# A change to a kernel

A Trainium2 kernel in Tile. Each change is traced through the code before it is run; then its result is given, and at the end why.

## The inputs

From the reference program:

~~~python
D_MODEL = 1024
BATCH = 1
SEQ = 1024
DEPTH = 1
DEC_BATCH = 1
DEC_SEQ = 64
PAST_LEN = 512
CHUNK = 64
Q_BLOCK = 128
GLA_HEADS = 4
GLA_DK = D_MODEL // 2 // GLA_HEADS
GLA_DV = D_MODEL // GLA_HEADS
GLA_QK = GLA_HEADS * GLA_DK
GLA_V = GLA_HEADS * GLA_DV
GLA_GATE_RANK = 16
GLA_GATE_TEMP = 16.0
SB_HEADS = 8
SB_DH = D_MODEL // SB_HEADS
SB_W = SB_HEADS * SB_DH
D_FF = 2816
LN_EPS = 1e-5
DN_ALPHA = (2 * DEPTH) ** 0.25
DN_BETA = (8 * DEPTH) ** -0.25
SPLITS = (GLA_QK, GLA_QK, GLA_V, GLA_V, GLA_GATE_RANK, SB_W, SB_W, SB_W, D_MODEL, D_MODEL)
D_IN = sum(SPLITS)
SPLIT_POINTS = tuple(int(v) for v in np.cumsum(SPLITS)[:-1])
kernel_name = 'gla_stickbreaking_macaron_deepnorm_stream'
_drawn_inputs = setup_inputs
def setup_inputs(seed: int = 0) -> dict:
    key = jax.random.key(seed)
    ks = iter(jax.random.split(key, 32))
    def nrm(shape, scale):
        return jax.random.normal(next(ks), shape, jnp.float32) * scale
    L = DEPTH
    return {
        'x_prompt': nrm((BATCH, SEQ, D_MODEL), 1.0),
        'x_sample': nrm((DEC_BATCH, DEC_SEQ, D_MODEL), 1.0),
        'state_gla': nrm((L, DEC_BATCH, GLA_HEADS, GLA_DK, GLA_DV), 1.0),
        'cache_sb_k': nrm((L, DEC_BATCH, PAST_LEN, SB_HEADS, SB_DH), 1.0),
        'cache_sb_v': nrm((L, DEC_BATCH, PAST_LEN, SB_HEADS, SB_DH), 1.0),
        'ffn1_w_in': nrm((L, D_MODEL, 2 * D_FF), D_MODEL ** -0.5),
        'ffn1_w_out': nrm((L, D_FF, D_MODEL), D_FF ** -0.5 * DN_BETA),
        'ln1_g': 1.0 + nrm((L, D_MODEL), 0.02),
        'ln1_b': nrm((L, D_MODEL), 0.02),
        'w_in': nrm((L, D_MODEL, D_IN), D_MODEL ** -0.5),
        'w_gla_gate_up': nrm((L, GLA_GATE_RANK, GLA_QK), GLA_GATE_RANK ** -0.5),
        'b_gla_gate': nrm((L, GLA_QK), 0.1),
        'g_gla_norm': 1.0 + nrm((L, GLA_HEADS, GLA_DV), 0.02),
        'w_gla_o': nrm((L, GLA_V, D_MODEL), GLA_V ** -0.5),
        'w_sb_o': nrm((L, SB_W, D_MODEL), SB_W ** -0.5),
        'w_out': nrm((L, D_MODEL, D_MODEL), D_MODEL ** -0.5 * DN_BETA),
        'ln2_g': 1.0 + nrm((L, D_MODEL), 0.02),
        'ln2_b': nrm((L, D_MODEL), 0.02),
        'ffn2_w_in': nrm((L, D_MODEL, 2 * D_FF), D_MODEL ** -0.5),
        'ffn2_w_out': nrm((L, D_FF, D_MODEL), D_FF ** -0.5 * DN_BETA),
        'ln3_g': 1.0 + nrm((L, D_MODEL), 0.02),
        'ln3_b': nrm((L, D_MODEL), 0.02),
    }
def setup_inputs(seed=0):
    import zlib
    import numpy as np
    out = dict(_drawn_inputs(seed))
    spreads = {}
    factors = {'cache_sb_k': 98.4,
     'g_gla_norm': 70.292,
     'ln2_g': 2.814,
     'ln2_b': 2.841,
     'ln3_g': 25.734,
     'ln3_b': 23.91,
     'cache_sb_v': 6.162}
    for name, (base, spread) in spreads.items():
        noise = np.random.default_rng([zlib.crc32(name.encode()), seed]).standard_normal(out[name].shape)
        drawn = base * np.exp(spread * noise) if base else spread * noise
        out[name] = __import__('jax').numpy.asarray(drawn.astype(out[name].dtype))
    for name, factor in factors.items():
        out[name] = (out[name] * factor).astype(out[name].dtype)
    return out
~~~

## The kernel

This version passes the check below. Parts that the changes do not touch are left out, as marked.

~~~python
from contextlib import ExitStack
from itertools import chain
import numpy as np
import concourse.bacc as bacc
import concourse.bass as bass
import concourse.tile as tile
from concourse import mybir
from concourse._compat import with_exitstack
from concourse.bass_utils import run_bass_kernel_spmd
from concourse.masks import make_identity
F32 = mybir.dt.float32
F32R = mybir.dt.float32r
U8 = mybir.dt.uint8
AF = mybir.ActivationFunctionType
ALU = mybir.AluOpType
PSUM = bass.MemoryType.PSUM
DRAM = bass.MemoryType.DRAM
P = 128
D = 1024
KT = D // P
TP = 1024
TS = 64
T = TP + TS
PAST = 512
DFF = 2816
NH = DFF // P
ALPHA = 2.0 ** 0.25
# ... lines 28 to 33 stand in the diff
SBH = 8
C_GQ, C_GK, C_GV, C_GR, C_LR = 0, 512, 1024, 2048, 3072
C_SQ, C_SK, C_SV, C_GA, C_GB = 3088, 4112, 5136, 6160, 7184
QSCALE = 128.0 ** -0.5
INV_TEMP = 1.0 / 16.0
V_LN1G, V_LN1B, V_LN2G, V_LN2B, V_LN3G, V_LN3B, V_BG, V_GN = 0, 8, 16, 24, 32, 40, 48, 52
NV = 60
def f32(ap):
    return ap.bitcast(F32)
def weave(main, filler):
    due = 0.0
    for want in main:
        due += want
        while due > 0:
            got = next(filler, None)
            if got is None:
                due = 0.0
                break
            due -= got
def drain(gen, us=None):
    for got in gen:
        if us is not None:
            us -= got
            if us <= 0:
                return
def alternate(*gens):
    gens = list(gens)
    while gens:
        for g in list(gens):
            want = next(g, None)
            if want is None:
                gens.remove(g)
            else:
                yield want
def cost(n, w):
    return n * w / 2400.0
@with_exitstack
def tile_encoder_layer(
    ctx: ExitStack,
    tc: tile.TileContext,
    x, state, cache_k, cache_v, vecs, lnrows,
    f1_in, f1_out, w_in, w_up, w_ao, w_bo, w_o, f2_in, f2_out,
    y_out, k_out, v_out, gla_p, gla_s,
# ... lines 77 to 96 stand in the diff
    nc.gpsimd.memset(ones, 1.0 / D)
# ... lines 98 to 119 stand in the diff
        nc.sync.dma_start(out=wup[:16, :], in_=w_up)
        nc.sync.dma_start(out=wup[16:, :], in_=w_up)
        wlr = wp.tile([P, 1024], F32, name="raw", tag="raw", bufs=3)
        wlr = wlr[:, : KT * 16].rearrange("p (k m) -> p k m", m=16)
        nc.sync.dma_start(
            out=wlr, in_=w_in[:, C_LR : C_LR + 16].rearrange("(k p) m -> p k m", p=P)
        )
        nc.scalar.copy(wlr2[:, :, :16], wlr)
# ... lines 128 to 134 stand in the diff
        )
        nc.vector.tensor_copy(causal, mf)
        for a in atts:
            nc.vector.memset(a, 0.0)
    def wraw(src, r0, c0):
        raw = wp.tile([P, 1024], F32, name="raw", tag="raw", bufs=3)
        rv = raw.rearrange("p (k m) -> p k m", m=256)
        nc.sync.dma_start(
            out=rv,
            in_=src[r0 : r0 + 512, c0 : c0 + 256].rearrange("(k p) m -> p k m", p=P),
        )
        return rv
    def wslot():
        wh = wp.tile([P, 1024], F32R, name="wh", tag="wh", bufs=4)
        wl = wp.tile([P, 1024], F32R, name="wl", tag="wl", bufs=4)
        return wh, wl
    def wsplit(oh, ol, src):
        nc.scalar.copy(oh, src)
        nc.gpsimd.tensor_tensor(ol, src, f32(oh), op=ALU.subtract)
    def wpair(src, c0):
        raws = [wraw(src, 0, c0), wraw(src, 512, c0)]
        out = []
        for j in range(2):
            wh, wl = wslot()
            wh = wh.rearrange("p (k m) -> p k m", m=P)
            wl = wl.rearrange("p (k m) -> p k m", m=P)
            for h in range(2):
                ks = slice(4 * h, 4 * h + 4)
# ... lines 163 to 165 left out
    def wtile(src, c0):
        raw = wp.tile([P, 1024], F32, name="raw", tag="raw", bufs=3)
        rv = raw.rearrange("p (k m) -> p k m", m=P)
        nc.sync.dma_start(out=rv, in_=src[:, c0 : c0 + P].rearrange("(k p) m -> p k m", p=P))
        wh, wl = wslot()
        wh = wh.rearrange("p (k m) -> p k m", m=P)
        wl = wl.rearrange("p (k m) -> p k m", m=P)
        for ks in (slice(0, 4), slice(4, 8)):
            wsplit(wh[:, ks, :], wl[:, ks, :], rv[:, ks, :])
        return wh, wl
    def whalves(src, c0, r0s=(0, 512)):
        out = []
        for r0 in r0s:
            rv = wraw(src, r0, c0)
            wh, wl = wslot()
            wh = wh.rearrange("p (k m) -> p k m", m=256)
            wl = wl.rearrange("p (k m) -> p k m", m=256)
            wsplit(wh, wl, rv)
            out.append((wh, wl))
        return out
    def aslot(name, w):
        th = ap.tile([P, KT, 384], F32R, name=name + "h", tag=name + "h")
        tl = ap.tile([P, KT, 384], F32R, name=name + "l", tag=name + "l")
        return th[:, :, :w], tl[:, :, :w]
    def mm3(ps, wts, act, w):
        wh, wl = wts
        xh, xl = act
        for k in range(KT):
# ... lines 194 to 201 stand in the diff
                nc.tensor.matmul(ps[:, :w], ones, t, start=(i == 0), stop=(i == len(parts) - 1))
            return ps[:, :w]
        s, sp = tmp(w, "s"), tmp(w, "s")
        nc.vector.tensor_add(s, acc[:, 0, :], acc[:, 1, :])
        for m in range(2, 5):
            nc.vector.tensor_add(s, s, acc[:, m, :])
        nc.gpsimd.tensor_tensor(sp, acc[:, 5, :], acc[:, 6, :], op=ALU.add)
        nc.gpsimd.tensor_tensor(sp, sp, acc[:, 7, :], op=ALU.add)
        nc.vector.tensor_add(s, s, sp)
        yield waits[0]
        mean = stat([s])
        parts = []
        for m in range(KT):
            nc.vector.tensor_tensor(acc[:, m, :], acc[:, m, :], mean, op=ALU.subtract)
            sq = tmp(w, "s" if m in (0, 5) else "sq")
            nc.scalar.activation(sq, acc[:, m, :], AF.Square)
            if m in (0, 5):
                parts.append(sq)
            elif m < 5:
                nc.vector.tensor_add(parts[0], parts[0], sq)
            else:
                nc.gpsimd.tensor_tensor(parts[1], parts[1], sq, op=ALU.add)
        yield waits[1]
        nc.vector.tensor_add(parts[0], parts[0], parts[1])
        var = stat(parts[:1])
        rstd = tmp(w, "r")
        nc.scalar.activation(rstd, var, AF.Sqrt, bias=eps)
        nc.vector.reciprocal(rstd, rstd)
        for m in range(KT):
            nc.vector.scalar_tensor_tensor(
                acc[:, m, :], acc[:, m, :], vec(gi + m), rstd, op0=ALU.mult, op1=ALU.mult
            )
            nc.scalar.activation(acc[:, m, :], acc[:, m, :], AF.Identity, bias=vec(bi + m))
            emit(m)
    def norm_split(c, acc, gi, bi, out, waits, after=None):
        slots = []
        def emit(m):
            if not slots:
                slots.append(out())
            oh, ol = slots[0]
# ... lines 242 to 248 stand in the diff
                emit(m)
    def ffn(X, acc, w_i, w_u, hp, pf, staged):
        hid = {}
        def gate_up(wg, wu, j, cs):
            for c in cs:
                w = CHUNKS[c][1]
                psg = mmps()
                mm3(psg, wg, X[c], w)
                yield cost(24, w)
                psu = pf.tile([P, 512], F32, name="up", tag="up", bufs=4)
                mm3(psu, wu, X[c], w)
                sg = tmp(w, "sg")
                nc.scalar.activation(sg, psg[:, :w], AF.Silu)
                nc.vector.scalar_tensor_tensor(
                    sg, sg, 0.5, psu[:, :w], op0=ALU.mult, op1=ALU.mult
                )
                hh = hp.tile([P, w], F32R, name="hh", tag=f"hh{c}", bufs=5)
                hl = hp.tile([P, w], F32R, name="hl", tag=f"hl{c}", bufs=5)
                nc.scalar.copy(hh, sg)
                nc.vector.tensor_tensor(hl, sg, f32(hh), op=ALU.subtract)
                hid[j, c] = (hh, hl)
                yield cost(24, w)
# ... lines 271 to 277 left out
        def gate_up_tiles(js, cs):
            for j in js:
                load_tiles(j, cs)
                yield from gate_up(*pairs.pop((j, cs)), j, cs)
        flip = [0]
        def out_tiles(js, cs):
            n = len(js)
            from_parts = staged and js[0] == 0
            for mp in range(KT // 2):
                raw = wp.tile([P, 1024], F32, name="raw", tag="raw", bufs=3)
# ... lines 288 to 294 left out
                wh, wl = wslot()
                wh = wh.rearrange("p (k m) -> p k m", m=256)[:, :n, :]
                wl = wl.rearrange("p (k m) -> p k m", m=256)[:, :n, :]
# ... lines 298 to 304 left out
                        ps = mmps() if flip[0] else pf.tile([P, 512], F32, name="up", tag="up", bufs=4)
# ... lines 306 to 323 left out
        def first(stage):
            for c in ALLC:
                stage(c)
                if c == 0:
                    w0 = wtile(w_i, 0), wtile(w_i, DFF)
                if c == 1:
                    pairs[1, ALLC] = wtile(w_i, P), wtile(w_i, DFF + P)
                drain(gate_up(*w0, 0, (c,)))
        def middle(extra=lambda: None):
            drain(gate_up_tiles((4,), ALLC))
            for g in range(4):
                drain(out_tiles(tuple(range(4 * g, 4 * g + 4)), ALLC))
                if g < 3:
                    drain(gate_up_tiles(range(4 * g + 5, 4 * g + 9), ALLC))
            drain(gate_up_tiles((17,), ALLC))
            extra()
            drain(gate_up_tiles((18,), (0, 1)))
            drain(out_tiles((16, 17), ALLC))
            drain(gate_up_tiles((19, 20, 21), (0, 1)))
            drain(out_tiles((18, 19, 20, 21), (0, 1)))
        def last():
            load_tiles(18, (2,))
            return chain(gate_up_tiles((18, 19, 20, 21), (2,)), out_tiles((18, 19, 20, 21), (2,)))
        return first, gate_up_tiles, middle, last
    H = [None, None, None]
    def gate_tiles(c0, dst, pairs):
        wts = [wpair(w_in, c0 + pairs[0] * 256)]
        def run():
            for i, mp in enumerate(pairs):
                w2 = wts.pop() if i == 0 else wpair(w_in, c0 + mp * 256)
                for c, (t0, w) in reversed(list(enumerate(CHUNKS))):
                    for j in range(2):
# ... lines 356 to 361 left out
                        yield cost(24, w)
        return run()
    TT = [(t0 + i, min(P, w - i), c, i) for c, (t0, w) in enumerate(CHUNKS) for i in range(0, w, P)]
    def token_major(c0, evac, cs=ALLC):
        hv = whalves(w_in, c0)
        for ti, (t0, n, c, i) in enumerate(TT):
            if c not in cs:
                continue
            ps = mmps()
            hh, hl = H[c]
            for k in range(KT):
                wh, wl = hv[k // 4]
                wh, wl = wh[:, k % 4, :], wl[:, k % 4, :]
                a, b = hh[:, k, i : i + n], hl[:, k, i : i + n]
                nc.tensor.matmul(ps[:n, :256], a, wh, start=(k == 0), stop=False)
                nc.tensor.matmul(ps[:n, :256], b, wh, start=False, stop=False)
# ... lines 378 to 426 stand in the diff
        t0, w = CHUNKS[c]
        ps = mmps()
        hh, hl = H[c]
        for k in range(KT):
            nc.tensor.matmul(ps[:32, :w], wlr2[:, k, :], hh[:, k, :], start=(k == 0), stop=False)
            nc.tensor.matmul(ps[:16, :w], wlr2[:, k, :16], hl[:, k, :], start=False, stop=(k == KT - 1))
        nc.scalar.copy(glr[:, t0 : t0 + w], ps[:32, :w])
    def gtmp(w):
        t = gp0.tile([P, 384], F32, name="gt", tag="gt", bufs=5)
        return t[:, :w]
    def gla_gates(hd, c, el):
        t0, w = CHUNKS[c]
        n64 = w // C64
        bg = vec(V_BG + hd)
        ps = mmps()
        nc.tensor.matmul(
            ps[:, :w], wup[:, hd * P : (hd + 1) * P], glr[:, t0 : t0 + w], start=True, stop=True
# ... lines 444 to 470 left out
    def gla_tiles(pool):
        return dict(
            qs=pool.tile([P, T], F32, name="qs", tag="qs"),
            q2=pool.tile([P, TP // P, C64], F32, name="q2", tag="q2"),
            kk=pool.tile([P, 9, 3 * C64], F32, name="kk", tag="kk"),
            kdt=pool.tile([P, 9, P], F32, name="kdt", tag="kdt"),
            v=pool.tile([P, 9, 256], F32, name="v", tag="v"),
            sg=gp0.tile([P, 2, T], F32, name="sg", tag="sg"),
            el=pool.tile([P, 27, 1], F32, name="el", tag="el"),
        )
    def gla_v(hd, g, cs):
        def evac(ti, n, ps):
            nc.vector.tensor_copy(g["v"][:n, ti, :], ps[:n, :256])
        yield from token_major(C_GV + hd * 256, evac, cs)
    def gla_r(hd, g, cs):
        wr = wpair(w_in, C_GR + hd * 256)
        for i in range(2):
            for c in cs:
                t0, w = CHUNKS[c]
                ps = mmps()
                mm3(ps, wr[i], H[c], w)
                nc.scalar.activation(g["sg"][:, i, t0 : t0 + w], ps[:, :w], AF.Silu)
                yield cost(24, w)
    def gla_qk(hd, g, cs):
# ... lines 495 to 497 left out
        for ci, c in enumerate(cs):
# ... lines 499 to 501 left out
            n64, np = w // C64, w // P
            pr = slice(t0 // P, t0 // P + np)
            ev, od = slice(0, 2 * np, 2), slice(1, 2 * np, 2)
# ... lines 505 to 522 left out
            k, e, d, kk = c64(ps[:, :w]), c64(enb), c64(ed), g["kk"]
# ... lines 524 to 536 left out
            yield 0.6
            tr = stps()
            nfull = 0
            for i in range(0, w, P):
                n = min(P, w - i)
                nc.tensor.transpose(tr[:n, i : i + P], ed[:, i : i + n], ident)
                if n == P:
                    nfull += 1
                else:
                    nc.scalar.copy(g["kdt"][:n, (t0 + i) // P, :], tr[:n, i : i + P])
            nc.scalar.copy(
                g["kdt"][:, t0 // P : t0 // P + nfull, :],
                tr[:, : nfull * P].rearrange("p (c t) -> p c t", t=P),
            )
# ... lines 551 to 570 stand in the diff
    def gla_attend(hd, g, want):
        qs, q2, kk, kdt, v, sg, el = (g[k] for k in ("qs", "q2", "kk", "kdt", "v", "sg", "el"))
        S = [None]
        def scores(c, i):
            t0, w = CHUNKS[c]
            n = min(P, w - i)
            p = (t0 + i) // P
            if n < P:
# ... lines 579 to 581 left out
            nc.tensor.matmul(
                aps[:C64, :C64], kk[:, p, :C64], qs[:, t0 + i : t0 + i + C64], start=True, stop=True
            )
            if n == P:
                nc.tensor.matmul(aps[:, C64:P], kk[:, p, C64:], q2[:, p, :], start=True, stop=True)
            u = pg.tile([P, 512], F32, name="u", tag="u", bufs=2)[:, :256]
            nc.tensor.matmul(u, kdt[:n, p, :], v[:n, p, :], start=True, stop=True)
            att = atts[natt[0] % NATT]
# ... lines 590 to 615 left out
        def norm(c, oc):
            t0, w = CHUNKS[c]
            s0, s1 = tmp(w, "s"), tmp(w, "s")
# ... lines 619 to 622 left out
            st = stps()
# ... lines 624 to 636 left out
        pend = None
        cur = scores(*steps[0])
        yield want
        for si, (c, i) in enumerate(steps):
# ... lines 641 to 643 left out
            if pend is not None:
                next(pend, None)
                pend = None
# ... lines 647 to 655 left out
    for hd in range(GH):
# ... lines 657 to 663 left out
        drain(fill)
# ... lines 665 to 678 left out
        hi, lo = dst
        nc.scalar.copy(hi, ps)
        nc.vector.tensor_tensor(lo, ps, f32(hi), op=ALU.subtract)
# ... lines 682 to 684 left out
        for c, (t0, w) in enumerate(CHUNKS):
# ... lines 686 to 693 left out
        for c, (t0, w) in enumerate(CHUNKS):
# ... lines 695 to 714 left out
        for n0, n1 in zip(cuts, cuts[1:]):
# ... lines 716 to 722 left out
        for t, fill in ((kneg, 1.0), (w, 0.0)):
# ... lines 724 to 758 left out
        kc = wp.tile([P, 1024], F32, name="raw", tag="raw", bufs=3).rearrange("p (j n) -> p j n", n=PAST)
# ... lines 760 to 774 left out
        js = slice(j * P, (j + 1) * P)
# ... lines 776 to 784 left out
        for t0, n, c, i in TT + [(None,) * 4]:
# ... lines 786 to 806 left out
    drain(sb_qk(0, qk))
    drain(sb_v(0, v))
    for hd in range(SBH):
# ... lines 810 to 821 left out
        if hd in gates:
            fills.append(gate_tiles(*gates[hd]))
            total += 21.8 * len(gates[hd][2])
        fill = chain(*fills)
        weave(sb_attend(hd, *qk, v, cache, total / 20.0), fill)
        drain(fill)
# ... lines 828 to 833 left out
    acc = [None, None, None]
# ... lines 835 to 843 left out
        t0, w = CHUNKS[c]
        oh, ol = dst
        for k in range(0, KT, 2):
            raw = wp.tile([P, 1024], F32, name="raw", tag="raw", bufs=3)
# ... lines 848 to 854 left out
        for mp in range(KT // 2):
# ... lines 856 to 864 left out
        t0, w = CHUNKS[c]
# ... lines 866 to 902 left out
    def norm2(c, after=None):
        def out():
            H2[c] = slot(f"X{c}")(c)
            return H2[c]
        return norm_split(c, acc[c], V_LN2G, V_LN2B, out, WAITS[3 + c], after)
    load_a(0, slot_b)
    drain(bridge)
    load_a(1, slot("X2"))
    part = branch_a((0, 1))
    drain(part, 20.0)
    load_b(0)
    drain(part, 15.0)
    load_b(1)
    drain(part)
    drain(branch_b((0, 1), {0: slot_b, 1: slot("X2")}))
    part = project_out((0, 1))
    drain(part, 30.0)
    load_a(2, slot("X0"))
    drain(part)
    part = branch_a((2,))
    drain(part, 6.0)
    load_b(2)
    weave(norm2(0, part), part)
    part = branch_b((2,), {2: slot_b})
    weave(norm2(1), part)
    drain(part)
    drain(project_out((2,)))
    bp_close()
    hp, hp_close = open_pool("hp2")
    pf, pf_close = open_pool("pf2", space=PSUM)
    def y_slot(name):
        return ap.tile([P, KT * 384], F32, name="y" + name, tag=name)
    def norm3(c, gain, bias, rows):
        t0, w = CHUNKS[c]
        for j, i in enumerate(range(0, w, P)):
            n = min(P, w - i)
            ps = []
            for h in range(2):
                ps.append(pf.tile([P, 512], F32, name="up", tag="up", bufs=4))
# ... lines 942 to 945 left out
            st = tp.tile([P, 2, 6], F32, name="bn", tag="bn", bufs=2)
# ... lines 947 to 955 left out
            for h in range(2):
# ... lines 957 to 961 left out
                eng = nc.vector if c == 2 else nc.gpsimd
# ... lines 963 to 965 left out
    first, gate_up_tiles, middle, last = ffn(H2, acc, f2_in, f2_out, hp, pf, False)
    fill = gate_up_tiles((0, 1, 2, 3), (0, 1))
    weave(norm2(2), fill)
    drain(fill)
    drain(gate_up_tiles((0, 1, 2, 3), (2,)))
    middle()
    fill = last()
    gb = y_slot("X0h")
    for j, r in enumerate((V_LN3G, V_LN3B)):
        nc.sync.dma_start(
            out=gb[:, j * D : (j + 1) * D],
            in_=lnrows[j].partition_broadcast(P),
        )
    gain, bias = gb[:, :D], gb[:, D : 2 * D]
    weave(chain(norm3(0, gain, bias, y_slot("X0l")), norm3(1, gain, bias, y_slot("X1h"))), fill)
    drain(fill)
    drain(norm3(2, gain, bias, y_slot("X1l")))
# ... lines 983 to 988 stand in the diff
    w_in, w_gla_gate_up, b_gla_gate, g_gla_norm, w_gla_o, w_sb_o, w_out, ln2_g, ln2_b,
    ffn2_w_in, ffn2_w_out, ln3_g, ln3_b,
):
    rows = [ln1_g, ln1_b, ln2_g, ln2_b, ln3_g, ln3_b, b_gla_gate, g_gla_norm]
    ins = {
        "x": np.concatenate([np.asarray(x_prompt)[0], np.asarray(x_sample)[0]], axis=0).T,
        "state": np.asarray(state_gla)[0, 0],
        "cache_k": np.asarray(cache_sb_k)[0, 0].reshape(PAST, D).T,
# ... lines 997 to 1004 stand in the diff
        "w_bo": np.asarray(w_sb_o)[0],
        "w_o": np.asarray(w_out)[0],
        "f2_in": np.asarray(ffn2_w_in)[0],
        "f2_out": np.asarray(ffn2_w_out)[0],
    }
    outs = {
        "y": (T, D),
        "k_new": (D, T),
        "v_new": (T, D),
# ... lines 1014 to 1018 left out
    aps += [nc.dram_tensor(n, s, F32, kind="ExternalOutput").ap() for n, s in outs.items()]
# ... lines 1020 to 1024 left out
    y, kn, vn = res["y"], res["k_new"].T, res["v_new"]
# ... lines 1026 to 1036 left out
~~~

## The check

Each version is built for the chip and then run in the instruction-level simulator with its race detector on. The run must end, and the outputs must be finite and agree with the reference within bounds. A version can fail by a data race, a semaphore race, a deadlock, NaN or inf, wrong values, a read of memory that it has not written, or a refusal by the build. The simulator fills memory that was never written with NaN and refuses most reads of bytes that still belong to an earlier tile. Tile gives a tile its slot at its first write; tiles of one tag take their slots in the order in which the code first writes them, while other ready work may be reordered; a deadlock over slots is found when the kernel is built. The race detector takes semaphore waits and drains, with what follows from them, as order. Queue order serves between TensorE's matmuls and transposes, except in the row-tile case below; on another engine it does not order a compute instruction's write after an earlier compute instruction's read, whatever the distance. It also counts as data races, when nothing orders them, two engines on one PSUM bank and 32-partition quadrant, reads included; two matmuls from different row tiles of one tiling mode into one bank and quadrant; and two Pool instructions in which different Q7 cores both read or both write the same 16 partitions, the cores being counted from each operand's start partition. A wait on an engine's compute instruction covers its earlier compute instructions. Most reads of SBUF or PSUM bytes last written under another tensor's name are refused, padding included.

## Change 1, to the kernel above

~~~diff
--- before.py
+++ after.py
@@ -28,6 +28,9 @@
 EPS = 1e-5
 CHUNKS = [(0, 384), (384, 384), (768, 320)]
 ALLC = (0, 1, 2)
+HW = 272
+NP = NH // 2
+KH = [(0, 4), (4, 4), (8, 3)]
 WAITS = [(3.0, 7.0), (2.0, 10.0), (2.0, 7.0), (3.0, 10.0), (8.0, 13.0), (4.5, 13.0)]
 C64 = 64
 GH = 4
@@ -77,20 +80,17 @@
 ):
     nc = tc.nc
     cp = ctx.enter_context(tc.tile_pool(name="cp", bufs=1))
-    wp = ctx.enter_context(tc.tile_pool(name="wp", bufs=1))
-    tp = ctx.enter_context(tc.tile_pool(name="tp", bufs=1))
-    ap = ctx.enter_context(tc.tile_pool(name="ap", bufs=1))
     dr = ctx.enter_context(tc.tile_pool(name="dr", bufs=1, space=DRAM))
-    pm = ctx.enter_context(tc.tile_pool(name="pm", bufs=3, space=PSUM))
     pst = ctx.enter_context(tc.tile_pool(name="pst", bufs=1, space=PSUM))
     def open_pool(name, **kw):
-        pool = tc.tile_pool(name=name, bufs=1, **kw)
+        pool = tc.tile_pool(name=name, bufs=1, reuse_waits="tile", **kw)
         return pool.__enter__(), lambda: pool.__exit__(None, None, None)
     d_h = dr.tile([D, T], F32, name="d_h")
     d_oa = dr.tile([D, T], F32, name="d_oa")
     d_ob = dr.tile([D, T], F32, name="d_ob")
     d_ga = dr.tile([D, T], F32, name="d_ga")
     d_gb = dr.tile([D, T], F32, name="d_gb")
+    d_hc = [dr.tile([P, 2, NP, 2 * HW], F32, name=f"d_hc{i}") for i in range(7)]
     ident = cp.tile([P, P], F32, name="ident")
     make_identity(nc, ident)
     ones = cp.tile([P, P], F32, name="ones")
@@ -98,22 +98,19 @@
     eps = cp.tile([P, 1], F32, name="eps")
     nc.gpsimd.memset(eps, EPS)
     vc = cp.tile([P, NV], F32, name="vc")
-    BUFS = {"s": 4, "sq": 3, "sg": 2, "r": 1}
+    temps = [None, None]
+    TW = [384]
     def tmp(w, tag):
-        t = tp.tile([P, 384], F32, name=tag, tag=tag, bufs=BUFS[tag])
+        pool, bufs = temps
+        t = pool.tile([P, TW[0]], F32, name=tag, tag=tag, bufs=bufs[tag])
         return t[:, :w]
     def mmps():
-        return pm.tile([P, 512], F32, name="mm", tag="mm")
+        return pm.tile([P, 512], F32, name="mm", tag="mm", bufs=3)
     def stps():
         return pst.tile([P, 512], F32, name="st", tag="st")
     def vec(i):
         return vc[:, i : i + 1]
-    wup = cp.tile([32, 512], F32, name="wup")
-    wlr2 = cp.tile([P, KT, 32], F32R, name="wlr2")
-    scan_mask = cp.tile([P, 384], F32, name="scan_mask")
-    causal = cp.tile([P, P], U8, name="causal")
     NATT = 3
-    atts = [cp.tile([P, P], F32, name=f"att{i}", tag=f"att{i}") for i in range(NATT)]
     def load_vectors():
         nc.sync.dma_start(out=vc, in_=vecs)
     def gla_constants():
@@ -128,7 +125,7 @@
         nc.vector.tensor_tensor(wlr2[:, :, 16:], wlr, f32(wlr2[:, :, :16]), op=ALU.subtract)
         nc.gpsimd.memset(scan_mask, 1.0)
         nc.gpsimd.memset(scan_mask.rearrange("p (c t) -> p c t", t=C64)[:, :, 0:1], 0.0)
-        mf = tmp(P, "r")
+        mf = tp.tile([P, 384], F32, name="r", tag="r")[:, :P]
         nc.gpsimd.memset(mf, 1.0)
         nc.gpsimd.affine_select(
             out=mf, in_=mf, pattern=[[1, P]], compare_op=ALU.is_ge, fill=0.0, base=0, channel_multiplier=-1
@@ -194,8 +191,7 @@
             nc.tensor.matmul(ps[:, :w], wh[:, k, :], xh[:, k, :], start=(k == 0), stop=False)
             nc.tensor.matmul(ps[:, :w], wh[:, k, :], xl[:, k, :], start=False, stop=False)
             nc.tensor.matmul(ps[:, :w], wl[:, k, :], xh[:, k, :], start=False, stop=(k == KT - 1))
-    def layer_norm(c, acc, gi, bi, emit, waits):
-        w = CHUNKS[c][1]
+    def layer_norm(w, acc, gi, bi, emit, waits):
         def stat(parts):
             ps = stps()
             for i, t in enumerate(parts):
@@ -242,7 +238,8 @@
             nc.scalar.copy(oh[:, m, :], acc[:, m, :])
             eng = nc.gpsimd if m % 2 else nc.vector
             eng.tensor_tensor(ol[:, m, :], acc[:, m, :], f32(oh[:, m, :]), op=ALU.subtract)
-        yield from layer_norm(c, acc, gi, bi, emit if after is None else lambda m: None, waits)
+        w = CHUNKS[c][1]
+        yield from layer_norm(w, acc, gi, bi, emit if after is None else lambda m: None, waits)
         if after is not None:
             drain(after)
             for m in range(KT):
@@ -378,49 +375,430 @@
                 nc.tensor.matmul(ps[:n, :256], a, wl, start=False, stop=(k == KT - 1))
             evac(ti, n, ps)
             yield cost(24, 256)
-    hp, hp_close = open_pool("hp")
-    pf, pf_close = open_pool("pf", space=PSUM)
-    xp, xp_close = open_pool("xp")
+    NPROD = 7
+    ORDER = {0: (0, 1, 5, 3, 2, 4, 6), 1: (2, 3, 4, 6, 0, 1, 5)}
+    ws, ws_close = open_pool("ws")
+    xa, xa_close = open_pool("xa")
+    xb, xb_close = open_pool("xb")
+    pq, pq_close = open_pool("pq", space=PSUM)
+    p1, p1_close = open_pool("p1", side="right")
+    def wform(src, n, eng):
+        wh = ws.tile([P, 4, P], F32R, name="wh", tag="wh", bufs=6)[:, :n, :]
+        wl = ws.tile([P, 4, P], F32R, name="wl", tag="wl", bufs=6)[:, :n, :]
+        nc.scalar.copy(wh, src)
+        eng.tensor_tensor(wl, src, f32(wh), op=ALU.subtract)
+        return wh, wl
+    def in_forms(A):
+        def add(a, b):
+            t = ws.tile([P, 4, P], F32, name="sm", tag="sm", bufs=2)
+            nc.vector.tensor_tensor(t, a, b, op=ALU.add)
+            return t
+        a11, a12, a21, a22 = A
+        yield wform(a11, 4, nc.gpsimd)
+        yield wform(a12, 4, nc.gpsimd)
+        s1 = add(a21, a22)
+        s2 = add(a11, s1)
+        yield wform(s2, 4, nc.vector)
+        yield wform(s1, 4, nc.vector)
+        f7 = wform(add(a11, a21), 4, nc.vector)
+        nc.vector.tensor_tensor(s2, s2, a12, op=ALU.add)
+        yield f7
+        yield wform(a22, 4, nc.gpsimd)
+        yield wform(s2, 4, nc.vector)
+    def ahead(gen, n):
+        from collections import deque
+        q = deque()
+        done = [False]
+        def pull():
+            if not done[0]:
+                try:
+                    q.append(next(gen))
+                except StopIteration:
+                    done[0] = True
+        for _ in range(n):
+            pull()
+        while q:
+            yield q.popleft()
+            pull()
+    def load_in(j, g):
+        raw = ws.tile([P, 1024], F32, name="raw", tag="raw", bufs=3)
+        r0 = (2 * j + g) * P
+        nc.sync.dma_start(out=raw, in_=f1_in[r0 : r0 + P, :])
+        v = raw.rearrange("p (k m) -> p k m", m=P)
+        return [v[:, :4], v[:, 4:]]
+    def load_gate_up(j):
+        return load_in(j, 0) + load_in(j, 1)
+    XC = {
+        c: [(xa, xb)[c].tile([P, 2, 4 * HW], F32R, name=f"xc{i}", tag=f"xc{i}") for i in range(NPROD)]
+        for c in range(2)
+    }
+    RAW = {(0, 0): 3, (0, 1): 4, (1, 1): 2, (1, 0): 5}
+    b12 = {}
+    def low(c, i):
+        return f32(XC[c][i])[:, 1, :]
+    def split(hi, lo, src, eng):
+        nc.scalar.copy(hi, src)
+        eng.tensor_tensor(lo, src, f32(hi), op=ALU.subtract)
+    def load_x(c, j, t):
+        t0 = (2 * c + t) * HW
+        nc.sync.dma_start(
+            out=low(c, RAW[j, t]).rearrange("p (k w) -> p k w", w=HW),
+            in_=x[j * 512 : (j + 1) * 512, t0 : t0 + HW].rearrange("(k p) w -> p k w", p=P),
+        )
+    def plain_x(c, j, t, eng):
+        i = {(0, 0): 0, (1, 0): 1, (1, 1): 6}.get((j, t))
+        if i is None:
+            tag = ("st", "hd")[c]
+            b12[c] = [p1.tile([P, 4 * HW], F32R, name="b12", tag=tag, bufs=3) for _ in range(2)]
+            hi, lo = b12[c]
+        else:
+            hi, lo = XC[c][i][:, 0, :], XC[c][i][:, 1, :]
+        split(hi, lo, low(c, RAW[j, t]), eng)
+    def combine_x(c, eng):
+        eng.tensor_tensor(low(c, 3), low(c, 3), low(c, 4), op=ALU.subtract)
+        eng.tensor_tensor(low(c, 4), low(c, 2), low(c, 4), op=ALU.subtract)
+        eng.tensor_tensor(low(c, 2), low(c, 2), low(c, 3), op=ALU.add)
+        eng.tensor_tensor(low(c, 5), low(c, 2), low(c, 5), op=ALU.subtract)
+        t = XC[c][2]
+        nc.scalar.mul(t[:, 0, :], low(c, 2), -1.0)
+        nc.vector.scalar_tensor_tensor(
+            t[:, 1, :], low(c, 2), -1.0, f32(t[:, 0, :]), op0=ALU.mult, op1=ALU.subtract
+        )
+        for i in (3, 4, 5):
+            split(XC[c][i][:, 0, :], XC[c][i][:, 1, :], low(c, i), eng)
+    def ev(tag):
+        return p1.tile([P, 2, HW], F32, name=tag, tag=tag)
+    hid = {}
+    def hidden(j):
+        if j not in hid:
+            hid[j] = p1.tile([P, 4 * HW], F32, name="hd", tag="hd", bufs=3).rearrange(
+                "p (t c w) -> p t c w", t=2, c=2
+            )
+        return hid[j]
+    def mm4(o, w, xh, xl, start, stop):
+        kw = dict(skip_group_check=True)
+        wh, wl = w
+        for k in range(4):
+            s = slice(k * HW, (k + 1) * HW)
+            nc.tensor.matmul(o, wh[:, k, :], xh[:, s], start=(start and k == 0), stop=False, **kw)
+            nc.tensor.matmul(o, wh[:, k, :], xl[:, s], start=False, stop=False, **kw)
+            nc.tensor.matmul(o, wl[:, k, :], xh[:, s], start=False, stop=(stop and k == 3), **kw)
+    def plain_gate_up(j, c, forms):
+        h = hidden(j)
+        def xs(jj, t):
+            i = {(0, 0): 0, (1, 0): 1, (1, 1): 6}.get((jj, t))
+            return b12[c] if i is None else (XC[c][i][:, 0, :], XC[c][i][:, 1, :])
+        banks = []
+        for g in range(2):
+            bank = pq.tile([P, 2, 512], F32, name="qb", tag="qb", bufs=2)
+            banks.append(bank)
+            w = forms[2 * g : 2 * g + 2]
+            for t in range(2):
+                for jj in range(2):
+                    mm4(bank[:, t, :HW], w[jj], *xs(jj, t), start=(jj == 0), stop=(jj == 1))
+            if g == 0:
+                g1 = ev("g1")
+                nc.scalar.activation(g1, bank[:, :, :HW], AF.Silu)
+        nc.vector.scalar_tensor_tensor(
+            h[:, :, c, :], g1, 0.5, banks[1][:, :, :HW], op0=ALU.mult, op1=ALU.mult
+        )
+    def gate_up(j, forms):
+        h = hidden(j)
+        a = pq.tile([P, 2, 512], F32, name="qa", tag="qa")
+        b = None
+        s1, u2, u3, g1, g2, v = (ev(n) for n in ("s1", "u2", "u3", "g1", "g2", "v"))
+        for i in range(NPROD):
+            w = next(forms)
+            if i in (1, 3):
+                b = pq.tile([P, 2, 512], F32, name="qb", tag="qb", bufs=2)
+            bank = a if i in (0, 2, 4, 5) else b
+            for c in range(2):
+                t = XC[c][i]
+                mm4(bank[:, c, :HW], w, t[:, 0, :], t[:, 1, :], start=i in (0, 1, 3), stop=True)
+            ps = bank[:, :, :HW]
+            if i == 0:
+                nc.scalar.copy(s1, ps)
+            elif i == 1:
+                nc.vector.tensor_tensor(g1, s1, ps, op=ALU.add)
+                nc.scalar.activation(g1, g1, AF.Silu)
+            elif i == 2:
+                nc.scalar.copy(u2, ps)
+            elif i == 4:
+                nc.scalar.copy(u3, ps)
+                nc.vector.tensor_tensor(v, u3, b[:, :, :HW], op=ALU.add)
+            elif i == 5:
+                nc.vector.scalar_tensor_tensor(h[:, 0], g1, -0.5, ps, op0=ALU.mult, op1=ALU.mult)
+            elif i == 6:
+                nc.vector.tensor_tensor(g2, u2, ps, op=ALU.add)
+                nc.scalar.activation(g2, g2, AF.Silu)
+                nc.vector.scalar_tensor_tensor(h[:, 1], v, -0.5, g2, op0=ALU.mult, op1=ALU.mult)
+            yield
+    def hidden_forms(p):
+        lo, hi = hid.pop(2 * p), hid.pop(2 * p + 1)
+        send = []
+        def flush():
+            while send:
+                i, st = send.pop()
+                nc.scalar.dma_start(out=d_hc[i][:, :, p, :], in_=f32(st).rearrange("p (c e) -> p c e", c=2))
+        def out(i, src, neg=False):
+            flush()
+            st = p1.tile([P, 4 * HW], F32R, name="st", tag="st", bufs=3)
+            v = st.rearrange("p (c h w) -> p c h w", c=2, h=2)
+            if neg:
+                nc.scalar.mul(v[:, :, 0, :], src, -1.0)
+                nc.vector.scalar_tensor_tensor(
+                    v[:, :, 1, :], src, -1.0, f32(v[:, :, 0, :]), op0=ALU.mult, op1=ALU.subtract
+                )
+            else:
+                nc.scalar.copy(v[:, :, 0, :], src)
+                nc.gpsimd.tensor_tensor(v[:, :, 1, :], src, f32(v[:, :, 0, :]), op=ALU.subtract)
+            send.append((i, st))
+        def two(a, b, op):
+            t = p1.tile([P, 2, HW], F32, name="ht", tag="ht", bufs=3)
+            nc.vector.tensor_tensor(t, a, b, op=op)
+            return t
+        b11, b12_, b21, b22 = lo[:, 0], lo[:, 1], hi[:, 0], hi[:, 1]
+        out(0, b11)
+        yield
+        n1 = two(b11, b12_, ALU.subtract)
+        out(1, b21)
+        yield
+        out(3, n1)
+        t2 = two(b22, n1, ALU.add)
+        yield
+        t4 = two(t2, b21, ALU.subtract)
+        out(5, t4)
+        yield
+        out(2, t2, True)
+        yield
+        out(4, two(b22, b12_, ALU.subtract))
+        yield
+        out(6, b22)
+        flush()
+        yield
+    gate = load_in(0, 0)
+    for jt in ((0, 0), (1, 0), (0, 1), (1, 1)):
+        load_x(0, *jt)
+    up = load_in(0, 1)
+    forms = []
+    forms.append(wform(gate[0], 4, nc.gpsimd))
+    plain_x(0, 0, 0, nc.vector)
+    forms.append(wform(gate[1], 4, nc.gpsimd))
+    plain_x(0, 1, 0, nc.vector)
+    plain_x(0, 0, 1, nc.vector)
+    plain_x(0, 1, 1, nc.vector)
+    forms += [wform(t, 4, nc.gpsimd) for t in up]
+    plain_gate_up(0, 0, forms)
+    for jt in ((0, 0), (1, 0), (0, 1), (1, 1)):
+        load_x(1, *jt)
+    for jt in ((0, 0), (1, 0), (0, 1), (1, 1)):
+        plain_x(1, *jt, nc.vector)
+    plain_gate_up(0, 1, forms)
+    forms = [wform(t, 4, nc.gpsimd) for t in load_gate_up(1)]
+    plain_gate_up(1, 0, forms)
+    combine_x(0, nc.vector)
+    plain_gate_up(1, 1, forms)
+    combine_x(1, nc.gpsimd)
+    js = range(2, NH)
+    forms = ahead((f for j in js for f in in_forms(load_gate_up(j))), 4)
+    pend = hidden_forms(0)
+    for j in js:
+        for _ in gate_up(j, forms):
+            next(pend, None)
+        if j % 2:
+            drain(pend)
+            pend = hidden_forms(j // 2)
+    drain(pend)
+    p1_close()
+    xb_close()
+    xa_close()
+    pq_close()
+    f2, f2_close = open_pool("f2")
+    pq, pq_close = open_pool("pq", space=PSUM)
+    acp, acp_close = open_pool("acp", side="right")
+    acc = [acp.tile([P, KT, 2 * HW], F32, name=f"acc{c}", tag=f"acc{c}") for c in range(2)]
+    lnp, lnp_close = open_pool("lnp", side="right")
+    temps[:] = lnp, {"s": 3, "sq": 2, "r": 1}
+    TW[0] = HW
+    A = {}
+    for ij in ((0, 0), (0, 1), (1, 1)):
+        A[ij] = f2.tile([P, 4, NP * P], F32, name="a%d%d" % ij, tag="a%d%d" % ij)
+    hf = {}
+    def load_hf(c, s, part):
+        i = ORDER[c][s]
+        if (c, s) not in hf:
+            par = (7 * c + s) % 2
+            hf[c, s] = f2.tile([P, NP, 2, HW], F32R, name=f"hf{par}", tag=f"hf{par}")
+        t = hf[c, s].rearrange("p k h w -> p k (h w)")
+        nc.sync.dma_start(out=f32(t[:, part, :]), in_=d_hc[i][:, c, part, :])
+    def load_block(ij):
+        for mp in range(4):
+            r0 = ((2 * ij[0] + ij[1]) * 4 + mp) * P
+            nc.sync.dma_start(out=A[ij][:, mp, :], in_=f1_out[r0 : r0 + P, :])
+    def load_acc(c):
+        for m in range(0, KT, 2):
+            nc.sync.dma_start(
+                out=acc[c][:, m : m + 2, :],
+                in_=x[m * P : (m + 2) * P, c * 2 * HW : (c + 1) * 2 * HW].rearrange("(k p) w -> p k w", p=P),
+            )
+    most, rest, whole = slice(0, NP - 1), slice(NP - 1, NP), slice(0, NP)
+    load_hf(0, 0, most)
+    load_block((0, 0))
+    load_hf(0, 1, most)
+    A[1, 0] = f2.tile([P, 4, NP * P], F32, name="a10", tag="a10")
+    load_block((0, 1))
+    load_hf(0, 0, rest)
+    load_hf(0, 1, rest)
+    load_acc(0)
+    load_block((1, 1))
+    load_block((1, 0))
+    FROM = {0: (0, 0), 1: (0, 1), 2: (0, 0), 3: (1, 1), 4: (1, 0), 5: (1, 1), 6: (0, 1)}
+    def units(c, s):
+        if (c, s) == (0, 0):
+            return [(mp, kh) for kh in KH for mp in range(4)]
+        return [(mp, kh) for mp in range(4) for kh in KH]
+    def out_forms():
+        n = 0
+        for c in range(2):
+            for s, i in enumerate(ORDER[c]):
+                if c == 1 and s in (2, 3, 4):
+                    load_block({2: (0, 0), 3: (1, 1), 4: (0, 1)}[s])
+                for mp, (k0, kn) in units(c, s):
+                    def blk(ij):
+                        return A[ij][:, mp, k0 * P : (k0 + kn) * P].rearrange("p (k m) -> p k m", m=P)
+                    def plus(a, b):
+                        nc.vector.tensor_tensor(blk(a), blk(a), blk(b), op=ALU.add)
+                    if c == 0 and i == 2:
+                        plus((0, 0), (1, 1))
+                    n += 1
+                    yield wform(blk(FROM[i]), kn, nc.vector if n % 5 in (1, 3) else nc.gpsimd)
+                    if c == 0:
+                        if i == 5:
+                            plus((1, 1), (1, 0))
+                        elif i == 3:
+                            plus((1, 0), (0, 0))
+                        elif i == 4:
+                            plus((0, 1), (0, 0))
+    def outs():
+        forms = ahead(out_forms(), 4)
+        banks = [None] * 4
+        fresh = [[True] * 4, [True] * 4]
+        for c in range(2):
+            seen = set()
+            def onto(m, h, ps, op):
+                a = acc[c][:, m, h * HW : (h + 1) * HW]
+                if (m, h) not in seen:
+                    seen.add((m, h))
+                    nc.vector.scalar_tensor_tensor(a, a, ALPHA, ps, op0=ALU.mult, op1=op)
+                else:
+                    nc.vector.tensor_tensor(a, a, ps, op=op)
+            for s, i in enumerate(ORDER[c]):
+                if (c, s) != (0, 0) and (c, s) != (1, 6):
+                    load_hf(*((c, s + 1) if s < 6 else (1, 0)), whole)
+                t = hf[c, s]
+                if c == 0 and s == 3:
+                    load_acc(1)
+                on_a = i in (0, 2, 4) or (c == 1 and i == 1)
+                new = i not in (2, 4, 1) if c == 0 else i not in (4, 1)
+                bank = None
+                for mp, (k0, kn) in units(c, s):
+                    wh, wl = next(forms)
+                    if k0 == 0:
+                        if on_a:
+                            if banks[mp] is None:
+                                banks[mp] = pq.tile([P, 512], F32, name=f"a{mp}", tag=f"a{mp}")
+                            bank = banks[mp]
+                        else:
+                            bank = pq.tile([P, 512], F32, name="b", tag="b", bufs=3)
+                    if on_a:
+                        bank = banks[mp]
+                    o = bank[:, :HW]
+                    acc_on = on_a and not new
+                    for k in range(kn):
+                        kk = k0 + k
+                        kw = dict(skip_group_check=True)
+                        xh, xl = t[:, kk, 0, :], t[:, kk, 1, :]
+                        nc.tensor.matmul(o, wh[:, k, :], xh, start=(kk == 0 and not acc_on), stop=False, **kw)
+                        nc.tensor.matmul(o, wh[:, k, :], xl, start=False, stop=False, **kw)
+                        nc.tensor.matmul(o, wl[:, k, :], xh, start=False, stop=(kk == NP - 1), **kw)
+                    if k0 + kn == NP:
+                        m = 2 * mp
+                        add, sub = ALU.add, ALU.subtract
+                        if i == 0:
+                            if c == 0:
+                                onto(m, 0, o, add)
+                            else:
+                                onto(m, 1, o, add)
+                                onto(m + 1, 0, o, sub)
+                                onto(m + 1, 1, o, sub)
+                        elif i == 1:
+                            onto(m, 0, o, add)
+                        elif i == 2:
+                            onto(m, 1, o, add)
+                        elif i == 3:
+                            onto(m, 1, o, add)
+                            onto(m + 1, 1, o, sub)
+                        elif i == 4:
+                            onto(m + 1, 0, o, sub)
+                            onto(m + 1, 1, o, sub)
+                        elif i == 5:
+                            onto(m + 1, 0, o, sub)
+                        else:
+                            onto(m, 1, o, add)
+                    yield c, cost(3 * kn, HW)
+    allouts = outs()
+    load_vectors()
+    first = []
+    for c, us in allouts:
+        if c == 1:
+            first.append(us)
+            break
+    fill = chain(first, (us for _, us in allouts))
+    H = [None, None, None]
     X = [None, None, None]
-    acc = [None, None, None]
-    def stage(c):
-        t0, w = CHUNKS[c]
-        xh, xl = aslot(f"X{c}", w)
-        for k in range(0, KT, 2):
-            xt = xp.tile([P, 2, 384], F32, name="xt", tag="xt", bufs=8)[:, :, :w]
-            nc.sync.dma_start(
-                out=xt, in_=x[k * P : (k + 2) * P, t0 : t0 + w].rearrange("(k p) w -> p k w", p=P)
-            )
-            nc.scalar.copy(xh[:, k : k + 2, :], xt)
-            nc.vector.tensor_tensor(
-                xl[:, k : k + 2, :], xt, f32(xh[:, k : k + 2, :]), op=ALU.subtract
-            )
-        X[c] = (xh, xl)
-    first, gate_up_tiles, middle, last = ffn(X, acc, f1_in, f1_out, hp, pf, True)
-    first(stage)
-    xp_close()
-    acp, acp_close = open_pool("acp", side="right")
-    for c in ALLC:
-        acc[c] = acp.tile([P, KT, CHUNKS[c][1]], F32, name=f"acc{c}", tag=f"acc{c}")
-    def finish1(c):
-        t0, w = CHUNKS[c]
-        def out():
-            H[c] = aslot(f"X{c}", w)
-            return H[c]
-        yield from norm_split(c, acc[c], V_LN1G, V_LN1B, out, WAITS[c])
+    class View:
+        def __init__(self, t0, w):
+            self.c = t0 // (2 * HW)
+            self.t0, self.w = t0 - self.c * 2 * HW, w
+        def __getitem__(self, idx):
+            _, m, _ = idx
+            return acc[self.c][:, m, self.t0 : self.t0 + self.w]
+    def norm1(t0, w, emit, waits):
+        yield from layer_norm(w, View(t0, w), V_LN1G, V_LN1B, emit, waits)
         for m in range(0, KT, 4):
             nc.sync.dma_start(
                 out=d_h[m * P : (m + 4) * P, t0 : t0 + w].rearrange("(k p) w -> p k w", p=P),
-                in_=acc[c][:, m : m + 4, :],
+                in_=View(t0, w)[:, slice(m, m + 4), :],
             )
-    load_vectors()
-    drain(gate_up_tiles((1, 2, 3), ALLC))
-    middle(gla_constants)
-    fill = last()
-    weave(alternate(finish1(0), finish1(1)), fill)
+    def split1(t0, w, m, lo_eng):
+        c = next(c for c, (a, n) in enumerate(CHUNKS) if a <= t0 < a + n)
+        a = t0 - CHUNKS[c][0]
+        oh, ol = (t[:, m, a : a + w] for t in H[c])
+        src = View(t0, w)[:, m, :]
+        nc.scalar.copy(oh, src)
+        lo_eng.tensor_tensor(ol, src, f32(oh), op=ALU.subtract)
+    nothing = lambda m: None
+    weave(chain(norm1(0, HW, nothing, (20.0, 9.0)), norm1(HW, HW, nothing, (9.0, 9.0))), fill)
     drain(fill)
-    pf_close()
-    hp_close()
+    pq_close()
+    lnp_close()
+    f2_close()
+    ws_close()
+    wp, wp_close = open_pool("wp")
+    tp, tp_close = open_pool("tp")
+    ap, ap_close = open_pool("ap")
+    mc, mc_close = open_pool("mc")
+    pm, pm_close = open_pool("pm", space=PSUM)
+    for c in ALLC:
+        H[c] = aslot(f"X{c}", CHUNKS[c][1])
+    for t0, w in ((0, 384), (384, 160)):
+        for m in range(KT):
+            split1(t0, w, m, nc.gpsimd if m % 2 else nc.vector)
+    wup = mc.tile([32, 512], F32, name="wup")
+    wlr2 = mc.tile([P, KT, 32], F32R, name="wlr2")
+    scan_mask = mc.tile([P, 384], F32, name="scan_mask")
+    causal = mc.tile([P, P], U8, name="causal")
+    atts = [mc.tile([P, P], F32, name=f"att{i}", tag=f"att{i}") for i in range(NATT)]
     gp0, gp0_close = open_pool("gp0")
     glr = gp0.tile([32, T], F32, name="glr")
     def low_rank(c):
@@ -551,20 +929,26 @@
     def gla_early(g):
         low_rank(0)
         yield 2.6
-        low_rank(1)
-        yield 2.6
-        yield from gla_v(0, g, (0, 1))
-        yield from gla_qk(0, g, (0, 1))
-        yield from gla_r(0, g, (0, 1))
+        yield from gla_v(0, g, (0,))
+        yield from gla_qk(0, g, (0,))
+        yield from gla_r(0, g, (0,))
+    def emit1(t0, w):
+        def emit(m):
+            split1(t0, w, m, nc.gpsimd if m % 2 else nc.vector)
+        return emit
+    temps[:] = tp, {"s": 4, "sq": 3, "sg": 2, "r": 1}
+    TW[0] = 384
+    gla_constants()
     g = gla_tiles(gp0)
     fill = gla_early(g)
-    weave(finish1(2), fill)
+    weave(chain(norm1(544, 224, emit1(544, 224), (3.0, 6.0)), norm1(768, 320, emit1(768, 320), (3.0, 6.0))), fill)
     acp_close()
     drain(fill)
+    low_rank(1)
     low_rank(2)
-    drain(gla_v(0, g, (2,)))
-    drain(gla_qk(0, g, (2,)))
-    drain(gla_r(0, g, (2,)))
+    drain(gla_v(0, g, (1, 2)))
+    drain(gla_qk(0, g, (1, 2)))
+    drain(gla_r(0, g, (1, 2)))
     gp1, gp1_close = open_pool("gp1")
     pg, pg_close = open_pool("pg", space=PSUM)
     natt = [0]
@@ -983,6 +1367,11 @@
     pf_close()
     hp_close()
     ac2_close()
+    mc_close()
+    ap_close()
+    tp_close()
+    wp_close()
+    pm_close()
 def kernel(
     x_prompt, x_sample, state_gla, cache_sb_k, cache_sb_v,
     ffn1_w_in, ffn1_w_out, ln1_g, ln1_b,
@@ -997,8 +1386,10 @@
         "cache_v": np.asarray(cache_sb_v)[0, 0].reshape(PAST, D),
         "vecs": np.concatenate([np.asarray(r).reshape(-1, P) for r in rows], axis=0).T,
         "lnrows": np.concatenate([np.asarray(ln3_g), np.asarray(ln3_b)], axis=0),
-        "f1_in": np.asarray(ffn1_w_in)[0],
-        "f1_out": np.asarray(ffn1_w_out)[0],
+        "f1_in": np.asarray(ffn1_w_in)[0]
+        .reshape(KT, P, 2, NH, P).transpose(3, 2, 1, 0, 4).reshape(NH * 2 * P, D),
+        "f1_out": np.asarray(ffn1_w_out)[0]
+        .reshape(NP, 2, P, 4, 2, P).transpose(4, 1, 3, 2, 0, 5).reshape(16 * P, NP * P),
         "w_in": np.asarray(w_in)[0],
         "w_up": np.asarray(w_gla_gate_up)[0],
         "w_ao": np.asarray(w_gla_o)[0],
~~~

### Trace

1. The diff, hunk by hunk.
- Constants `HW = 272`, `NP = 11`, `KH`.
- Pools: `wp`, `tp`, `ap` and `pm` open later; `open_pool` gains `reuse_waits="tile"`; seven DRAM tiles `d_hc` appear.
- `tmp` takes its pool from `temps`; `mmps` names `bufs=3`; `wup`, `wlr2`, `scan_mask`, `causal` and `atts` move to a later pool `mc`.
- `mf` comes straight from `tp`; `layer_norm` takes `w`.
- The large hunk replaces FFN1: seven products per hidden block instead of eight, with pools `ws`, `xa`, `xb`, `p1`, `pq`, then `f2`, `acp`, `lnp`. Tags include `raw`, `wh`, `wl`, `sm`, `xc*`, `st`, `hd`, `ht`, `g1`, `qa`, `qb`, `hf*`, `a*`, `b`.
- GLA's early work covers chunk 0 only; closing calls are added at the end; the host reorders `f1_in` and `f1_out`.

2. Algebra of the seven products. `in_forms` yields a11, a12, a11+a21+a22, a21+a22, a11+a21, a22, and the third plus a12. After `combine_x`, with `RAW` placing b11 in 3, b12 in 4, b22 in 2 and b21 in 5: operand 3 is b11-b12, 4 is b22-b12, 2 is -(b22+b11-b12), 5 is b22+b11-b12-b21. This is Winograd's scheme with the up rows negated. Bank `a` gathers products 0, 2, 4, 5 and ends as minus up for the first token half; the factor `-0.5` restores the sign. `g2` is u2 plus products 3 and 6, the gate for the second half. `v` reads `b` before product 6 adds to it. The values agree.

3. PSUM in phase 1. `qa` holds one two-bank tile, `qb` two, `pst` one bank: 2 + 4 + 1 = 7 of 8. Each `[:, c, :HW]` or `[:, t, :HW]` starts 512 fp32 apart, so each group has its own 2 KiB bank. The Trainium skill (PSUM page) says that a first matmul clears bits over its whole bank; no second group is open in that bank, so `start=i in (0, 1, 3)` is sound. Phase 2 has four `a` banks, three `b` banks and `pst`: 8.

4. SBUF in bytes. Phase 1: `xc` 14 x 8704 = 121856; `ws` 12288 + 24576 + 4096 = 40960; `p1` 13056 + 13056 + 6528 + 13056 = 45696; `cp` about 1312. The total is 209824. Phase 2: `ws` 40960, four `A` tiles of 22528 = 90112, `hf` 47872, `acc` 34816, `lnp` 6528, `cp` 1312, in all 221600. The Trainium skill (SBUF page) gives 224 KiB = 229376 active and about 208 KiB = 212992 after the descriptor scratch. Does phase 2 exceed the limit? The passing code held together `wp` 45056, `tp` at least 15360, `ap` 73728, `hp` 43520, `acp` 34816 and `cp` 7584, at least 220064, which is already above 212992. So the smaller figure is not the limit in force here. 221600 stays under 229376, though the exact limit is not printed.

5. Slots of tag `hd` in `p1`, `bufs=3`. Two kinds of tile share it: `hid[j] = p1.tile([P, 4 * HW], F32, name="hd", tag="hd", bufs=3)` and, through `tag = ("st", "hd")[c]`, both halves of `b12[1]`. First writes, in code order:
- `plain_gate_up(0, 0, forms)` ends in a `scalar_tensor_tensor` into `h[:, :, c, :]`: `hid[0]`, first slot.
- `plain_x(1, 0, 1)` splits into `hi, lo = b12[c]`: second and third slots.
- `plain_gate_up(0, 1, forms)` writes the rest of `hid[0]`: no new slot.
- `plain_gate_up(1, 0, forms)` ends by writing `hid[1]`: a fourth tile.

One of the first three must be released before that last write.

6. Can `hid[0]` be released by then? Its reader is `hidden_forms(0)`, with `lo, hi = hid.pop(2 * p), hid.pop(2 * p + 1)` and, for example, `out(0, b11)`. That generator is first advanced inside the loop at j = 2, after every `plain_gate_up`, and it also reads `hid[1]`. So `hid[0]` stays live.

7. Can `b12[1]` be released by then? `xs` returns `b12[c] if i is None` for block (0, 1), which is met when t = 1, jj = 0, for both g = 0 and g = 1. With c = 1 these matmuls run in `plain_gate_up(0, 1)` and again in `plain_gate_up(1, 1)`. The last reads are therefore the g = 1 matmuls of `plain_gate_up(1, 1)`, which the code writes after the stalled write. Nothing in data flow makes them wait for `hid[1]`, so reordering might let them go first, if their PSUM is free.

8. Slots of `qb`, two. Number its tiles: `plain_gate_up(0, 0)` q0, q1; (0, 1) q2, q3; (1, 0) q4, q5; (1, 1) q6, q7. While the `hid[1]` write is stalled, q4 is already read by its Silu, so q6 can take its slot. q5 is read as `banks[1][:, :, :HW]` by the stalled instruction, so q5 is held. q7, which receives the g = 1 matmuls, needs the slot of q5 or q6.

9. Can q6 be released instead? Its reader is `nc.scalar.activation(g1, bank[:, :, :HW], AF.Silu)` into a new `g1`. `ev` passes no `bufs`, and the pool opens with `bufs=1`. The earlier `g1` of (1, 0) is an input of the stalled `scalar_tensor_tensor`, so the new `g1` gets no slot, this Silu cannot run, and q6 is held. The other order of choosing slots gives no way out either.

10. The cycle closes: the write of `hid[1]` waits for a `hd` slot; that waits for the last matmuls on `b12[1]`; these write q7, which waits for q5 or q6; both wait for the write of `hid[1]`. All loop values are static, so every schedule meets it.

11. The same for c = 0. `b12[0]` takes two of three `st` slots, and `st` has no other user before `hidden_forms(0)`; its last reads, in `plain_gate_up(1, 0)`, come before. No cycle there.

12. Remaining places. `p1` and `acp` open on the right, and the left pools close in reverse order: `xb`, `xa`, then `f2`, `ws`. `wp`, `tp`, `ap` and `pm` are used by closures called only after they open. In phase 2 `FROM` and the `plus` updates build forms from the four blocks in place, and c = 1 reloads three of them; no earlier failure shows.

13. Weighing: algebra, banks and space show no prior refusal. The certain fault is four live `hd` tiles in three slots, with `qb` and `g1` preventing the release. Forecast: a deadlock over slots, found when the kernel is built.

Verdict before the run: it deadlocks (chance of passing: 4 in 100).

### Result

The version deadlocked.

~~~text
DeadlockException: Deadlock detected!
Tile hd_385 (needed by I-486, InstTensorScalarPtr from kernel.py::502) is waiting for a slot of tag 'hd' (without tag= or offset=, a tile's tag is its name) of pool 'p1' (bufs=3); all of that tag's slots are held by b12_258, b12_259, hd_148.
Tile qb_550 (needed by I-551, InstMatmult from kernel.py::483) is waiting for a slot of tag 'qb' (without tag= or offset=, a tile's tag is its name) of pool 'pq' (bufs=2); all of that tag's slots are held by qb_437, qb_499.
Tile g1_548 (needed by I-549, InstActivation from kernel.py::501) is waiting for a slot of tag 'g1' (without tag= or offset=, a tile's tag is its name) of pool 'p1' (bufs=1); all of that tag's slots are held by g1_435.
Tile raw_1026 (needed by I-1027, InstDMACopy from kernel.py::426) is waiting for a slot of tag 'raw' (without tag= or offset=, a tile's tag is its name) of pool 'ws' (bufs=3); all of that tag's slots are held by raw_1024, raw_782, raw_784.
Tile sm_932 (needed by I-933, InstTensorTensor from kernel.py::394) is waiting for a slot of tag 'sm' (without tag= or offset=, a tile's tag is its name) of pool 'ws' (bufs=2); all of that tag's slots are held by sm_855, sm_857.
Tile wh_820 (needed by I-822, InstTensorCopy from kernel.py::388) is waiting for a slot of tag 'wh' (without tag= or offset=, a tile's tag is its name) of pool 'ws' (bufs=6); all of that tag's slots are held by wh_377, wh_381, wh_628, wh_640, wh_747, wh_786.
Tile qa_896 (needed by I-907, InstMatmult from kernel.py::483) is waiting for a slot of tag 'qa' (without tag= or offset=, a tile's tag is its name) of pool 'pq' (bufs=1); all of that tag's slots are held by qa_613.
If the tiles on a line above must be live at the same time, raise bufs= for their tag or give some of them another tag.
  line 1411, in kernel: with tile.TileContext(nc) as tc:
~~~

## Trying a fix

Steps 5 to 10 found it: `hd_385` is the fourth tile behind `b12_258`, `b12_259` and `hd_148`; `qb_550` and `g1_548` are the rest of the cycle. A repair can supply a fourth `hd` slot, named at both allocations; `st` can keep three.

~~~diff
--- before.py
+++ after.py
@@ -450,5 +450,5 @@
         if i is None:
             tag = ("st", "hd")[c]
-            b12[c] = [p1.tile([P, 4 * HW], F32R, name="b12", tag=tag, bufs=3) for _ in range(2)]
+            b12[c] = [p1.tile([P, 4 * HW], F32R, name="b12", tag=tag, bufs=(3, 4)[c]) for _ in range(2)]
             hi, lo = b12[c]
         else:
@@ -472,5 +472,5 @@
     def hidden(j):
         if j not in hid:
-            hid[j] = p1.tile([P, 4 * HW], F32, name="hd", tag="hd", bufs=3).rearrange(
+            hid[j] = p1.tile([P, 4 * HW], F32, name="hd", tag="hd", bufs=4).rearrange(
                 "p (t c w) -> p t c w", t=2, c=2
             )
~~~

With four slots `hid[1]` is written at once, which frees `qb` and `g1`, so the last matmuls on `b12[1]` can run. Later at most three hidden tiles are live. The slot adds 4352 bytes: phase 1 goes from 209824 to 214176, below the 221600 of phase 2. The waits on `raw`, `sm`, `wh` and `qa` look like consequences. The main risk is a race or wrong value that the deadlock hid. Chance of passing: 83 in 100.

The patched version was refused by the build.

~~~text
DOES NOT COMPILE: [INTERNAL_ERROR] [NCC_INLA001] Unhandled exception with message: === BIR verification failed ===
Reason: Instruction output is consumed by FP32r matmult I-716 but is not rounded to FP32r
Instruction: I-119
Opcode: DMACopy
Instruction Source: (DMACopy: I-119)Source Kernel "kernel:"File "kernel.py",line 444
Output index: 0
Argument AP:
Access Pattern: [[2176,128],[272,4],[1,272]]
Offset: 1088
Memory Location: {xc2_102}@SB<0,60832>(128x8704)#Internal DebugInfo: <xc2_102||[128, 2, 1088]>
[cut]
~~~

### A second try, on top of the first

The first fault is gone; the build now shows one that the deadlock hid. The cut message says that DMACopy I-119 writes `xc2_102` unrounded, while FP32r matmult I-716 consumes it. Offset 1088 is half 1: `low` makes an F32 view of an F32R tile, `load_x` fills it with b22, and `combine_x` computes there in F32. Its last write is F32R, yet the earlier DMA is refused, so raw data needs a memory location of its own. A repair must supply that within the space: F32 tiles can take the slots of `xc3` and `xc4` until the F32R tiles follow, and the slots of the dead `b12[c]` can hold two differences. `load_hf` makes the same slip; a Pool DMA can cast into F32R, and its values are already rounded.

~~~diff
--- before.py
+++ after.py
@@ -430,11 +430,17 @@
         return load_in(j, 0) + load_in(j, 1)
     XC = {
-        c: [(xa, xb)[c].tile([P, 2, 4 * HW], F32R, name=f"xc{i}", tag=f"xc{i}") for i in range(NPROD)]
+        c: [
+            (xa, xb)[c].tile(
+                [P, 2, 4 * HW], F32 if i in (3, 4) else F32R,
+                name=f"xr{i}" if i in (3, 4) else f"xc{i}", tag=f"xc{i}"
+            )
+            for i in range(NPROD)
+        ]
         for c in range(2)
     }
-    RAW = {(0, 0): 3, (0, 1): 4, (1, 1): 2, (1, 0): 5}
+    RAW = {(0, 0): (3, 0), (0, 1): (3, 1), (1, 1): (4, 0), (1, 0): (4, 1)}
     b12 = {}
-    def low(c, i):
-        return f32(XC[c][i])[:, 1, :]
+    def low(c, r):
+        return XC[c][r[0]][:, r[1], :]
     def split(hi, lo, src, eng):
         nc.scalar.copy(hi, src)
@@ -456,15 +462,20 @@
         split(hi, lo, low(c, RAW[j, t]), eng)
     def combine_x(c, eng):
-        eng.tensor_tensor(low(c, 3), low(c, 3), low(c, 4), op=ALU.subtract)
-        eng.tensor_tensor(low(c, 4), low(c, 2), low(c, 4), op=ALU.subtract)
-        eng.tensor_tensor(low(c, 2), low(c, 2), low(c, 3), op=ALU.add)
-        eng.tensor_tensor(low(c, 5), low(c, 2), low(c, 5), op=ALU.subtract)
+        tag = ("st", "hd")[c]
+        d3, d4 = [p1.tile([P, 4 * HW], F32, name="cx", tag=tag, bufs=(3, 4)[c]) for _ in range(2)]
+        b11, b12r, b22, b21 = (low(c, r) for r in ((3, 0), (3, 1), (4, 0), (4, 1)))
+        eng.tensor_tensor(d3, b11, b12r, op=ALU.subtract)
+        eng.tensor_tensor(d4, b22, b12r, op=ALU.subtract)
+        eng.tensor_tensor(b22, b22, d3, op=ALU.add)
+        eng.tensor_tensor(b21, b22, b21, op=ALU.subtract)
         t = XC[c][2]
-        nc.scalar.mul(t[:, 0, :], low(c, 2), -1.0)
+        nc.scalar.mul(t[:, 0, :], b22, -1.0)
         nc.vector.scalar_tensor_tensor(
-            t[:, 1, :], low(c, 2), -1.0, f32(t[:, 0, :]), op0=ALU.mult, op1=ALU.subtract
+            t[:, 1, :], b22, -1.0, f32(t[:, 0, :]), op0=ALU.mult, op1=ALU.subtract
         )
-        for i in (3, 4, 5):
-            split(XC[c][i][:, 0, :], XC[c][i][:, 1, :], low(c, i), eng)
+        split(XC[c][5][:, 0, :], XC[c][5][:, 1, :], b21, eng)
+        for i, src in ((3, d3), (4, d4)):
+            XC[c][i] = (xa, xb)[c].tile([P, 2, 4 * HW], F32R, name=f"xc{i}", tag=f"xc{i}")
+            split(XC[c][i][:, 0, :], XC[c][i][:, 1, :], src, eng)
     def ev(tag):
         return p1.tile([P, 2, HW], F32, name=tag, tag=tag)
@@ -631,5 +642,5 @@
             hf[c, s] = f2.tile([P, NP, 2, HW], F32R, name=f"hf{par}", tag=f"hf{par}")
         t = hf[c, s].rearrange("p k h w -> p k (h w)")
-        nc.sync.dma_start(out=f32(t[:, part, :]), in_=d_hc[i][:, c, part, :])
+        nc.gpsimd.dma_start(out=t[:, part, :], in_=d_hc[i][:, c, part, :])
     def load_block(ij):
         for mp in range(4):
~~~

No F32 write then shares a tile with an F32R matmul operand. The raw tiles are released before `xc3` and `xc4` are written again, and the differences wait only for the last reads of `b12[c]`, so no slot cycle opens and the space stays at 214176 bytes. The risks are whether the verifier takes the casting DMA into `hf` as rounded, and a later fault that the refusal hid. Passing looks somewhat likelier than not. Chance of passing: 68 in 100.

The patched version passed the check.

The run confirms, though the patched version was not run on a chip, that four `hd` slots and separate F32 tiles cure both faults for the check. The seven products stay; `xc3` and `xc4` are now written only once the raw tiles are released. "`load_hf` makes the same slip" is unproven: no message names it, and its data was split into F32R before `d_hc`. Its move from the SP queue to Pool was not tested alone.

## Why change 1 failed

Two rules decide the case. By the check, a tile takes its slot at its first write; it keeps that slot until its accesses are done, as the held slots in the message show. In the first FFN of the kernel before the change, input and hidden tiles shared no tag: `hh` and `hl` had tags of their own for each chunk, and the input was staged under `xt`.

The second rule is the verifier's, as its message gives it: an output that an FP32r matmult consumes must be rounded to FP32r. The refusal shows that a later F32R write over the same bytes, the last `scalar_tensor_tensor` of `combine_x`, does not lift this for the first write, a DMA of raw `x`. Before the change `stage` loaded `x` into the F32 tile `xt`, and only the copy and the subtraction wrote the F32R tiles.

On a chip. The build stops while the instructions are being ordered, so no program exists and nothing reaches a chip.

The trace in hindsight. Steps 5 to 10 decided the deadlock and hold. Step 9's closing claim about another choice of slots was asserted rather than traced, and the message, which shows the end of one schedule, does not test it.

Step 1 is too wide where it gives seven products per hidden block: blocks 0 and 1 run the plain eight, in `plain_gate_up`.

The trace missed the second fault. Step 2 followed the raw blocks through `RAW` and `combine_x` for their values, which the passing run bears out, but did not ask in which dtype they were written; steps 12 and 13 saw no other failure.

Step 4 left the exact SBUF limit open. The patched version leaves the phase 2 allocations unchanged, so the 221600 bytes counted there fit.

To carry over. When a change lends a tag's slots to temporary tiles, count the tiles live at each first write, and follow the last readers of the borrowed slots through their PSUM and single-buffered temporaries to see whether they need the stalled write. Then check the dtype of every write into a tile that an FP32r matmul reads, including writes that are later overwritten.
